# A change to a kernel

A Trainium2 kernel in raw Bass. Each change is traced through the code before it is run; then its result is given, and at the end why.

## The inputs

From the reference program:

~~~python
D_MODEL = 1024
BATCH = 1
SEQ = 1024
DEPTH = 1
CHUNK = 64
CONV_DIM = 512
CONV_WIDTH = 31
SB_HEADS = 8
SB_HEAD_DIM = 64
SB_DIM = SB_HEADS * SB_HEAD_DIM
Q_BLOCK = 128
N_BRANCH = 2
PEER_HEADS = 8
PEER_KEY_DIM = 256
PEER_HALF = PEER_KEY_DIM // 2
N_KEYS = 128
N_EXPERTS = N_KEYS * N_KEYS
PEER_TOPK = 16
TOKEN_BLOCK = 128
LN_EPS = 1e-5
DEEPNORM_ALPHA = (2.0 * DEPTH) ** 0.25
DEEPNORM_BETA = (8.0 * DEPTH) ** -0.25
COL_CONV = 0
COL_Q = COL_CONV + 2 * CONV_DIM
COL_K = COL_Q + SB_DIM
COL_V = COL_K + SB_DIM
COL_GATE = COL_V + SB_DIM
IN_COLS = COL_GATE + N_BRANCH * D_MODEL
kernel_name = "hybrid_conv_stickbreak_peer_deepnorm"
_drawn_inputs = setup_inputs
def setup_inputs(seed: int = 0) -> dict:
    key = jax.random.key(seed)
    ks = jax.random.split(key, 24)
    L, D = DEPTH, D_MODEL
    f32 = jnp.float32
    nrm = lambda k, shape, s: jax.random.normal(k, shape, f32) * s
    x = jax.random.normal(ks[0], (BATCH, SEQ, D), f32)
    w_in = nrm(ks[1], (L, D, IN_COLS), D ** -0.5)
    col_scale = jnp.ones((IN_COLS,), f32).at[COL_V:COL_GATE].set(DEEPNORM_BETA)
    w_in = w_in * col_scale
    b_in = nrm(ks[2], (L, IN_COLS), 0.02)
    conv_w_dw = nrm(ks[3], (L, CONV_WIDTH, CONV_DIM), CONV_WIDTH ** -0.5)
    conv_b_dw = nrm(ks[4], (L, CONV_DIM), 0.02)
    conv_ln_g = 1.0 + nrm(ks[5], (L, CONV_DIM), 0.02)
    conv_ln_b = nrm(ks[6], (L, CONV_DIM), 0.02)
    conv_w_pw2 = nrm(ks[7], (L, CONV_DIM, D), DEEPNORM_BETA * CONV_DIM ** -0.5)
    conv_b_pw2 = nrm(ks[8], (L, D), 0.02)
    sb_w_o = nrm(ks[9], (L, SB_DIM, D), DEEPNORM_BETA * SB_DIM ** -0.5)
    w_out = nrm(ks[10], (L, D, D), DEEPNORM_BETA * D ** -0.5)
    b_out = nrm(ks[11], (L, D), 0.02)
    ln1_g = 1.0 + nrm(ks[12], (L, D), 0.02)
    ln1_b = nrm(ks[13], (L, D), 0.02)
    peer_w_q = nrm(ks[14], (L, D, PEER_HEADS * PEER_KEY_DIM), D ** -0.5)
    peer_keys_1 = nrm(ks[15], (L, PEER_HEADS, N_KEYS, PEER_HALF), PEER_HALF ** -0.5)
    peer_keys_2 = nrm(ks[16], (L, PEER_HEADS, N_KEYS, PEER_HALF), PEER_HALF ** -0.5)
    peer_u = nrm(ks[17], (L, N_EXPERTS, D), D ** -0.5)
    peer_v = nrm(ks[18], (L, N_EXPERTS, D), DEEPNORM_BETA)
    ln2_g = 1.0 + nrm(ks[19], (L, D), 0.02)
    ln2_b = nrm(ks[20], (L, D), 0.02)
    return {"x": x, "w_in": w_in, "b_in": b_in,
            "conv_w_dw": conv_w_dw, "conv_b_dw": conv_b_dw,
            "conv_ln_g": conv_ln_g, "conv_ln_b": conv_ln_b,
            "conv_w_pw2": conv_w_pw2, "conv_b_pw2": conv_b_pw2,
            "sb_w_o": sb_w_o, "w_out": w_out, "b_out": b_out,
            "ln1_g": ln1_g, "ln1_b": ln1_b,
            "peer_w_q": peer_w_q, "peer_keys_1": peer_keys_1, "peer_keys_2": peer_keys_2,
            "peer_u": peer_u, "peer_v": peer_v,
            "ln2_g": ln2_g, "ln2_b": ln2_b}
def setup_inputs(seed=0):
    import zlib
    import numpy as np
    out = dict(_drawn_inputs(seed))
    spreads = {}
    factors = {'b_in': 3.204,
     'conv_b_dw': 3.484,
     'conv_ln_g': 4.199,
     'conv_ln_b': 4.323,
     'conv_b_pw2': 2.834,
     'ln2_g': 2.836,
     'ln2_b': 2.949}
    for name, (base, spread) in spreads.items():
        noise = np.random.default_rng([zlib.crc32(name.encode()), seed]).standard_normal(out[name].shape)
        drawn = base * np.exp(spread * noise) if base else spread * noise
        out[name] = __import__('jax').numpy.asarray(drawn.astype(out[name].dtype))
    for name, factor in factors.items():
        out[name] = (out[name] * factor).astype(out[name].dtype)
    return out
~~~

## The kernel

This version passes the check below. Parts that the changes do not touch are left out, as marked.

~~~python
import math
from contextlib import ExitStack
import concourse.bass as bass
from concourse import mybir
F32 = mybir.dt.float32
F32R = mybir.dt.float32r
BF16 = mybir.dt.bfloat16
U32 = mybir.dt.uint32
ALU = mybir.AluOpType
ACT = mybir.ActivationFunctionType
AX_X = mybir.AxisListType.X
P = 128
D = 1024
S = 1024
# ... lines 15 to 24 left out
PH = 8
NKEY = 128
# ... lines 27 to 43 left out
    def __init__(self, eng, sem, base=0, started=None):
        self.eng, self.sem, self.base, self.n, self.started = eng, sem, base, 0, started
# ... lines 46 to 52 left out
class Again:
    def __init__(self, sem, spent):
        self.sem, self.spent = sem, spent
def wait_again(eng, again, value):
    eng.wait_ge(again.sem, again.spent + value)
# ... lines 58 to 64 left out
DENSE = 2
GB = NB - DENSE
TURNS = GB * PH
STEPS = TOPK // 2
ALONE = 3
# ... lines 70 to 95 left out
SLABS = ([(0, h) for h in range(PH)] + [(0, h) for h in range(ALONE)] + [(1, h) for h in range(PH)]
# ... lines 97 to 104 left out
    b, h = r // PH, head_of(r)
    if b >= BLK:
        return LATE_SLAB + h + (PH if b > BLK and h < ALONE_LATE else 0)
    return PH + h if b > 0 and h < ALONE else h
def slab_alone(i):
    return i < ALONE or LATE_SLAB <= i < LATE_SLAB + ALONE_LATE
def slab_blocks(i):
    if slab_alone(i):
        return 0, 1
    return (1, BLK) if PH <= i < LATE_SLAB or i >= LATE_SLAB + PH else (0, BLK)
def slab_in_turn(t):
    if t <= LATE_SLAB - 3:
        return t + 2
    return t - 30 + LATE_SLAB if 30 <= t < 30 + PH + ALONE_LATE else None
U0 = 32 * STEPS
V_STEPS = 36
U_STEPS = TURNS * STEPS - U0 - V_STEPS
PICK0 = 32 * STEPS
PICK_PARTS = 4
NT = NKEY
# ... lines 125 to 132 stand in the diff
G_STEPS = 24
KEPT = 2
def g_first(o):
    return GROUPS * o // G_STEPS
def g_full(i):
    return G_STEP0 + next(o for o in range(1, G_STEPS + 1) if g_first(o) >= GROUPS // 16 * (i + 1))
def v_chunk(c):
    return (c - KEPT) % (NT // CH)
def v_expert(n):
    return v_chunk(n // CH) * CH + n % CH
def u_first(s):
    return NT * s // U_STEPS
def v_first(v):
    return NT * v // V_STEPS
def w_step(q):
    return U_STEPS + max(v for v in range(V_STEPS) if v_first(v) <= q * HALF_CH)
def dense_head(k):
    return (1 + k // DENSE) % PH
def build(nc, xT_d, x_d, w_proj_d, w_v_d, w_mix_d, w_out_d, slabs_d, uv_d, ut_d, cols_d, bv_d,
          b_out_d, ln1_g_d, ln1_b_d, ln2_g_d, ln2_b_d, g_d, act_d, out_d):
    ctx = ExitStack()
    with ctx:
        def sem(name):
            return ctx.enter_context(nc.semaphore(name))
        LOW, HIGH = 96, 205
        def overlay(name, first, last, dt):
            with ExitStack() as below:
                if first:
                    below.enter_context(nc.sbuf_tensor(name + "_below", [P, first * KB], F32))
                return below.enter_context(nc.sbuf_tensor(name, [P, (last - first) * KB], dt))
        arena_low = overlay("arena_low", 0, LOW, F32)
        arena_high = overlay("arena_high", LOW, HIGH, F32)
        x_hi_bytes = overlay("x_hi_bytes", 64, 80, F32R)
        wv_hi_bytes = overlay("wv_hi_bytes", 80, 96, F32R)
        w_bytes = overlay("w_bytes", 112, 144, F32R)
        branch_w_bytes = overlay("branch_w_bytes", 144, 160, F32R)
# ... lines 169 to 177 stand in the diff
            arena, first = (arena_low, 0) if kib < LOW else (arena_high, LOW)
            flat = arena[:, int((kib - first) * KB):int((kib - first) * KB) + n]
            if len(shape) == 1:
                return flat
            if len(shape) == 2:
                return flat.rearrange("p (a b) -> p a b", b=shape[1])
            return flat.rearrange("p (a b c) -> p a b c", b=shape[1], c=shape[2])
        def halves(ap):
            return ap.rearrange("p (a b) -> p a b", b=HALF)
        kT = at(0, PAIRS, S)
        v_early, v_late = at(16, BLK, HALF), at(56, BLK, HALF)
        q_late = at(48, PAIRS, HALF)
        q_early = at(48, PAIRS, HALF)
        conv_h = [at(40, CC, HALF), at(56, CC, HALF)]
        def v_block(b):
            return v_early[:, b - BLK, :] if b >= BLK else v_late[:, b, :]
        xT = at(160, KD, HALF)
        x_hi_r = x_hi_bytes[:, :].rearrange("p (a b) -> p a b", b=HALF)
        x_lo_r = x_lo_bytes[:, :].rearrange("p (a b) -> p a b", b=HALF)
        w_ring = at(128, 4, KD, P)
# ... lines 198 to 201 left out
        wv_hi_r = wv_hi_bytes[:, :].rearrange("p (a b) -> p a b", b=HALF)
# ... lines 203 to 210 left out
        def split_products(out, w_pair, x_pair, first, last):
            (w_hi, w_lo), (x_hi, x_lo) = w_pair, x_pair
            nc.tensor.matmul(out, w_hi, x_hi, start=first, stop=False)
            nc.tensor.matmul(out, w_hi, x_lo, start=False, stop=False)
            return nc.tensor.matmul(out, w_lo, x_hi, start=False, stop=last)
# ... lines 216 to 250 left out
        stick_late = at(36, S)
        xT_late = at(0, KD, HALF)
        w_mix_late = [at(64, 3 * D), at(76, 3 * D)]
        gate_late = at(36, 2, HALF)
        w_out_late = [at(56, 2, D), at(64, 2, D), at(0, 2, D), at(8, 2, D)]
        ring = at(96, RING, 2 * D)
        store = at(160, BLK - 1, PH, 2 * NKEY)
        ln2_g_bc = at(184, D)
        ln2_b_bc = at(188, D)
        pre2 = at(192, D)
        onehot = at(196, TOPK, 2 * TOPK)
        onehot_row = at(196, HALF)
        cand = at(198, TOPK, TOPK)
        diag = at(199, DIAGS, QUAD)
        live = at(200, 2 * NKEY)
        gates = at(201, BLK * PH, TOPK)
        idx_f = at(203, TOPK)
        top_v = at(203.125, 2, TOPK)
        soft = at(203.25, TOPK)
        two_eyes = at(203.5, 2 * P)
# ... lines 271 to 285 stand in the diff
        d_onehot = at(25, TOPK, 2 * TOPK)
        d_cand = at(27, TOPK, TOPK)
        picks = at(28, DENSE, 3, P)
        picksT = at(25, DENSE, 3, P)
        d_top_v = at(31, 2, TOPK)
        d_top_s = at(31.125, TOPK)
        d_soft = at(31.1875, TOPK)
        d_den, d_rden = at(31.25, 1), at(31.2578125, 1)
        d_top_i = at(31.3125, 2, TOPK).bitcast(U32)
        d_pos = at(31.4375, TOPK).bitcast(U32)
        d_pos_ab = at(31.5, TOPK, 2).bitcast(U32)
        dense_y = [at(64 + 4 * j, D) for j in range(DENSE)]
        def small(name, shape, dt=F32):
            return ctx.enter_context(nc.sbuf_tensor(name, [P] + shape, dt))
        cols = small("cols", [N_COLS])
        q_bias8 = small("q_bias8", [CC])
        ones_row = ctx.enter_context(nc.sbuf_tensor("ones_row", [1, P], F32))
        stats = small("stats", [2, 6])
        mv = small("mv", [2])
        std = small("std", [1])
# ... lines 306 to 322 left out
        ps = ctx.enter_context(nc.psum_tensor("ps", [P, 8, HALF], F32))
        ps_flat = ps[:, :, :].rearrange("p a b -> p (a b)")
        xT_in = [sem(f"xT_in{k}") for k in range(KD)]
        cols_in = sem("cols_in")
        w_in = [sem(f"w_in{j}") for j in range(4)]
# ... lines 328 to 347 left out
        z_done = sem("z_done")
# ... lines 349 to 359 left out
        wbranch_in = [sem(f"wbranch_in{j}") for j in range(4)]
        gates_done = sem("gates_done")
# ... lines 362 to 367 left out
        w_rounded = sem("w_rounded")
        w_split = sem("w_split")
        branch_done = sem("branch_done")
        sigs_ready = sem("sigs_ready")
# ... lines 372 to 391 left out
        q_ready = sem("q_ready")
# ... lines 393 to 439 left out
        values_read = sem("values_read")
        gate_late_psum = sem("gate_late_psum")
        gate_tanh = sem("gate_tanh")
        gate_late_ready = sem("gate_late_ready")
        branch_late = sem("branch_late")
        mix_late_step = sem("mix_late_step")
        mixed_late = sem("mixed_late")
        rows_spread = sem("rows_spread")
        slab_late_in = [Again(wgate_in[i], 16 * KD) for i in range(2)]
        u_in = [Again(xT_in[i], 32 if i < PAIRS else 16) for i in range(USLOTS)]
        u_used = Again(z_done, 32)
        act_ready = Again(rest_done, 32)
        act_stored = [Again(wout_in[i], 16) for i in range(2)]
        d_step = Again(beta_done, 32)
        d_shifted = Again(stick_done, 32)
        d_exp = Again(att_done, 32)
        picked = Again(turned, 32)
        picks_turned = Again(v_done, 4)
        picks_ready = Again(v_read, 4)
        hot_ready = Again(att_kq_done, 32)
# ... lines 460 to 474 stand in the diff
        def query_bank(i):
            return 2 if i < 2 else 4
        def score_bank(i):
            return 5 if slab_alone(i) else 6
        def beside_u(i):
            return i >= LATE_SLAB + 2
        def q_half_bank(i, half):
            return 4 if beside_u(i) else 4 + half
        def pair_bank(i, pair):
            if beside_u(i):
                return 4 if pair else 7
            return 6 + pair
        def y_bank(pb):
            return 0
        spread_rows = [ln2_g_bc, ln2_b_bc, b_out_bc[1], ln1_g_bc[1], ln1_b_bc[1]]
        def rows_at(G):
            early, late = 6 * STEPS, OUT0 - 2
            return {early: [0], early + 1: [1], late: [2], late + 1: [3, 4]}.get(G, [])
        def row_bank(n):
            return 6 if n == 4 else 4
# ... lines 495 to 497 left out
        def _(sp_eng):
            sp_eng.dma_start(w_ring[:, 0, :, :].rearrange("p a b -> p (a b)"), w_proj_d[0, :, :]).then_inc(w_in[0], 16)
            for k in range(KD):
                sp_eng.dma_start(xT[:, k, :], xT_d[:, k, 0, :]).then_inc(xT_in[k], 16)
            sp_eng.dma_start(cols[:, :], cols_d).then_inc(cols_in, 16)
            for j in range(1, 4):
                sp_eng.dma_start(w_ring[:, j, :, :].rearrange("p a b -> p (a b)"), w_proj_d[j, :, :]).then_inc(w_in[j], 16)
            sp_eng.dma_start(w_v, w_v_d).then_inc(wv_in, 16)
            sp_eng.dma_start(bv_early, bv_d.partition_broadcast(P)).then_inc(bv_in, 16)
            with sp_eng.Fori(1, 4) as it:
                for j in range(4):
                    sp_eng.wait_ge(proj_done, (it - 1) * 4 + j + 1)
                    sp_eng.dma_start(w_ring[:, j, :, :].rearrange("p a b -> p (a b)"),
                                     w_proj_d[it * 4 + j, :, :]).then_inc(w_in[j], 16)
            def load_gate(m):
                sp_eng.dma_start(w_gate[:, m % 2, :], w_mix_d[m, :, 0:2 * D]).then_inc(wgate_in[m % 2], 16)
            def load_branch(m):
                sp_eng.dma_start(w_branch[:, m % 4, :], w_mix_d[m, :, 2 * D:3 * D]).then_inc(wbranch_in[m % 4], 16)
# ... lines 516 to 527 left out
            for m in range(2, KD):
                sp_eng.wait_ge(gates_done, 2 * m - 2)
# ... lines 530 to 532 left out
            sp_eng.wait_ge(gates_done, 2 * KD)
# ... lines 534 to 546 left out
            def load_slab(i):
                c, h = SLABS[i]
# ... lines 549 to 551 left out
            def load_slab_late(i, half):
                _, h = SLABS[i]
# ... lines 554 to 572 left out
            def load_part(i):
# ... lines 574 to 580 left out
                sp_eng.dma_start(w_part[i % 4], src).then_inc(w_in[i % 4], 16)
            def load_xT_late(p):
                sp_eng.wait_ge(z_late, 2 * BLK * (p + 1))
                sp_eng.dma_start(xT_late[:, 2 * p:2 * p + 2, :], xT_d[:, 2 * p:2 * p + 2, 1, :]).then_inc(xT_in[p], 16)
            def load_wout_late(q):
                sp_eng.dma_start(w_out_late[q], w_out_d[:, 2 * q:2 * q + 2, :]).then_inc(w_in[q], 16)
# ... lines 587 to 644 left out
            for half in range(2):
                load_slab_late(LATE_SLAB, half)
            load_x(BLK + 3)
            for half in range(2):
                load_slab_late(LATE_SLAB + 1, half)
            def load_u(n):
                if n == 0:
                    sp_eng.wait_ge(score_psum, LATE_SLAB + 1)
                    sp_eng.wait_ge(wout_done, NB)
                if n >= USLOTS:
                    wait_again(sp_eng, u_used, n - USLOTS + 1)
                sp_eng.dma_start(u_slot[n % USLOTS].rearrange("p a b -> p (a b)"), ut_d[n, :, :]).then_inc(u_in[n % USLOTS].sem, 16)
            def store_act(c):
                wait_again(sp_eng, act_ready, CH // 2 * (c + 1))
                sp_eng.dma_start(act_d[c, :, :], act_out[c % 2].rearrange("p a b -> p (a b)")).then_inc(act_stored[c % 2].sem, 16)
            def store_g(i):
                wait_again(sp_eng, g_read, 4 * (i + 1))
                sp_eng.dma_start(g_d[i, :, :], g_out[i % 2].rearrange("p a b -> p (a b)")).then_inc(g_stored[i % 2].sem, 16)
            def load_v(n):
                if n == 0:
# ... lines 665 to 671 stand in the diff
            def load_g(c, part):
                if c == 0 and part == 0:
                    for i in range(2):
                        wait_again(sp_eng, g_stored[i], 16 * 16 // 2)
                if c >= 2:
                    wait_again(sp_eng, w_mul, 2 * c - 2)
                bs, e = slice(8 * part, 8 * part + 8), v_chunk(c) * CH * 16
                src = g_d[bs, :, e:e + CH * 16].rearrange("a p b -> p a b")
                sp_eng.dma_start(g_in[c % 2][:, bs, :], src).then_inc(g_loaded[c % 2].sem, 16)
            def load_act(q):
                if q == 2 * KEPT:
                    for i in range(2):
                        wait_again(sp_eng, act_stored[i], 16 * (NT // CH - KEPT) // 2)
                wait_again(sp_eng, v_used, HALF_CH * (q - 3))
                hs = slice(q % 2 * HALF_CH * DENSE * P, (q % 2 + 1) * HALF_CH * DENSE * P)
                sp_eng.dma_start(act_q[q % 4].rearrange("p a b -> p (a b)"),
                                 act_d[v_chunk(q // 2), :, hs]).then_inc(act_loaded[q % 4].sem, 16)
            for n in range(NT):
                load_u(n)
                for i in range(LATE_SLAB + 2, len(SLABS)):
# ... lines 692 to 704 left out
            for i in range(16):
                if u_first(g_full(i)) + USLOTS >= NT:
# ... lines 707 to 710 left out
            for n in range(NT):
                if n % 4 == 2 and 2 * KEPT <= (n + 6) // 4 < NQ:
                    load_act((n + 6) // 4)
                c, o = divmod(n + 11, CH)
                if o in (0, 4) and 2 <= c < NT // CH:
# ... lines 716 to 718 left out
            for j in range(DENSE):
# ... lines 720 to 764 left out
        def _(pe):
            pe.wait_ge(consts, 6)
            with pe.Fori(0, 4) as it:
                for j in range(4):
                    pe.wait_ge(w1_split, it * 4 + j + 1)
                    pe.wait_ge(psum_read[j], START + it)
                    for k in range(KD):
                        if j == 0:
                            pe.wait_ge(x_split, k + 1)
                        last = split_products(ps[:, 2 * j + 1, :], (w1_hi_r[:, j, k, :], w1_lo_r[:, j, k, :]),
                                              (x_hi_r[:, k, :], x_lo_r[:, k, :]), k == 0, k == KD - 1)
                    last.then_inc(proj_done, 1)
            def value_block(b):
# ... lines 778 to 780 left out
                for k in range(KD):
# ... lines 782 to 784 left out
                    last = split_products(ps[:, j, :], (x_hi_r[:, k, ts], x_lo_r[:, k, ts]),
# ... lines 786 to 841 left out
            def gate_group(n):
                m, g = n // 2, n % 2
                pe.wait_ge(w_split, n + 1)
                if n >= 2:
                    pe.wait_ge(sigs_ready, n - 1)
                for k in range(KD):
                    ws = slice(g * D + k * P, g * D + (k + 1) * P)
                    last = split_products(ps[:, 6 + g, :], (w_hi_r[:, m % 2, ws], w_lo_r[:, m % 2, ws]),
                                          (x_hi_r[:, k, :], x_lo_r[:, k, :]), k == 0, k == KD - 1)
                last.then_inc(gates_done, 1)
# ... lines 852 to 868 left out
            for m in range(KD):
                pe.wait_ge(w_split, 2 * KD + m + 1)
                if m >= 3:
                    pe.wait_ge(mixed, m - 2)
                for y, hi, lo in ((0, conv_hi_r, conv_lo_r), (1, att_hi_r, att_lo_r)):
                    if m == 0 and y == 1:
                        pe.wait_ge(out_read, PAIRS)
                    for k in range(CC):
                        ws = slice(y * HALF + k * P, y * HALF + (k + 1) * P)
                        last = split_products(ps[:, 2 * (m % 3) + y, :], (branch_hi_r[:, m % 4, ws], branch_lo_r[:, m % 4, ws]),
                                              (hi[:, k, :], lo[:, k, :]), k == 0, k == CC - 1)
                last.then_inc(branch_done, 1)
            def wout_mm(pb, k0, k1):
# ... lines 882 to 890 left out
                for k in range(k0, k1):
                    if pb == 0:
                        pe.wait_ge(mixed, k + 1)
                    if c == 1 and k % 2 == 0:
                        pe.wait_ge(w_in[k // 2], (4 + PARTS // 4 + 1) * 16)
# ... lines 896 to 919 left out
            def queries_block(i):
                c, _ = SLABS[i]
# ... lines 922 to 935 left out
            def first_queries():
# ... lines 937 to 939 left out
                def first_scores(half):
                    hs = slice(half * P, (half + 1) * P)
                    pe.wait_ge(q_ready, half + 1)
                    return nc.tensor.matmul(ps[:, 4 + half, 0:NKEY], qT_block[:, half, :], keys[:, hs], start=True, stop=True)
# ... lines 944 to 953 left out
            def queries_chunk(i, half, k0, k1):
                c, _ = SLABS[i]
# ... lines 956 to 958 left out
                if k0 == 0:
# ... lines 960 to 965 left out
                    if q_half_bank(i, half) == q_half_bank(i, 0) and half == 1:
                        pe.wait_ge(q_ready, 2 * i + 1)
# ... lines 968 to 973 left out
            def scores(i):
                c, _ = SLABS[i]
                j0, j1 = slab_blocks(i)
                pe.wait_ge(q_ready, 2 * i + 2)
# ... lines 978 to 981 left out
                elif ALONE < i < LATE_SLAB:
# ... lines 983 to 1026 left out
            def part_columns(i, k0, k1):
                if k0 == 0:
                    pe.wait_ge(w_in[i % 4], (4 + i // 4 + 1) * 16)
# ... lines 1030 to 1040 left out
            def part_values(k):
                i = 2 * PAIRS + k // 2
                if k % 2 == 0:
                    pe.wait_ge(w_in[i % 4], (4 + i // 4 + 1) * 16)
# ... lines 1045 to 1111 left out
            def late_gates(m, g, k0, k1):
# ... lines 1113 to 1116 left out
                for k in range(k0, k1):
                    if m == 0 and g == 0 and k % 2 == 0:
                        pe.wait_ge(xT_in[k // 2], 32)
# ... lines 1120 to 1135 left out
            def beside(t, g):
# ... lines 1137 to 1151 left out
                elif 4 * PAIRS <= k < 4 * PAIRS + KD:
# ... lines 1153 to 1198 left out
            def turn_picks(j):
                pe.wait_ge(score_ready, len(SLABS))
                wait_again(pe, picked, DENSE * PH)
# ... lines 1202 to 1204 left out
            def u_tile(n):
                if n == 0:
                    pe.wait_ge(q_ready, 2 * (LATE_SLAB + 2))
# ... lines 1208 to 1210 left out
                wait_again(pe, u_in[n % USLOTS], 16 * (n // USLOTS + 1))
                o = n % 2 * 2 * P
                for k in range(KD):
                    last = nc.tensor.matmul(ps[:, 5 + n % 4 // 2, o:o + 2 * P], u_slot[n % USLOTS][:, k, :],
                                            x1T[:, BLK - DENSE:BLK, k, :], start=(k == 0), stop=(k == KD - 1),
                                            skip_group_check=True)
                last.then_inc(u_used.sem, 1)
            def g_group(i):
                wait_again(pe, hot_ready, i + 1)
                if i == 0:
                    wait_again(pe, picks_ready, DENSE)
                if i >= 2:
                    wait_again(pe, g_read, i - 1)
                for q in range(4):
                    last = nc.tensor.matmul(ps[:, (4, 7)[i % 2], q * P:(q + 1) * P], hot[:, i % 2, q, 0:P],
                                            hot[:, i % 2, q, P:2 * P], start=True, stop=True, skip_group_check=True)
                last.then_inc(g_psum.sem, 1)
            def v_tile(n):
                if n == 0:
                    wait_again(pe, act_ready, NT // 2)
# ... lines 1231 to 1244 stand in the diff
                    for j in range(DENSE):
                        turn_picks(j)
                if 0 <= s < U_STEPS:
                    for n in range(u_first(s), u_first(s + 1)):
                        u_tile(n)
                o = s - G_STEP0
                if 0 <= o < G_STEPS:
                    for i in range(g_first(o), g_first(o + 1)):
                        g_group(i)
                v = s - U_STEPS
                if 0 <= v < V_STEPS:
                    for n in range(v_first(v), v_first(v + 1)):
                        v_tile(n)
            def select(t, g):
                i = slab_in_turn(t)
                if i is None:
                    return
                if slab_alone(i):
                    if g == (1 if t == 0 else 6):
                        queries_block(i)
# ... lines 1265 to 1312 left out
        def _(act):
            def round_w1(j):
                nc.scalar.activation(w1_hi_r[:, j, :, :], w_ring[:, j, :, :], ACT.Copy).then_inc(w1_rounded, 1)
            act.wait_ge(w_in[0], 16)
            round_w1(0)
            for k in range(KD):
                act.wait_ge(xT_in[k], 16)
                nc.scalar.activation(x_hi_r[:, k, :], xT[:, k, :], ACT.Copy).then_inc(x_rounded, 1)
            for j in range(1, 4):
                act.wait_ge(w_in[j], 16)
# ... lines 1323 to 1327 left out
            def next_w1(it, j):
                if it < 3:
                    act.wait_ge(w_in[j], it * 16 + 32)
# ... lines 1331 to 1347 left out
            for c in range(CC):
                for k in range(2 * c, 2 * c + 2):
                    nc.scalar.activation(wv_hi_r[:, k, :], w_v[:, k, :], ACT.Copy).then_inc(wv_rounded, 1)
# ... lines 1351 to 1353 left out
            def round_w(m):
                act.wait_ge(wgate_in[m % 2], (m // 2 + 1) * 16)
                for g in range(2):
                    nc.scalar.activation(w_hi_r[:, m % 2, g * D:(g + 1) * D], w_gate[:, m % 2, g * D:(g + 1) * D],
                                         ACT.Copy).then_inc(w_rounded, 1)
# ... lines 1359 to 1372 left out
            round_w(0)
            round_w(1)
# ... lines 1375 to 1384 left out
            def weights_out(n, hd):
# ... lines 1386 to 1389 left out
                nc.scalar.activation(att_kq[:, 2 * (n % 2) + hd, 0:w], ps[:, 2 + hd, 0:w],
                                     ACT.Copy).then_inc(att_kq_done, 1)
            def evacuate(p):
                act.wait_ge(av_done, BLK * p + BLK)
                nc.scalar.activation(att_hi_r[:, p, :], ps[:, 4 + p % 2, :], ACT.Copy).then_inc(x_rounded, 1)
            def round_conv(c):
                act.wait_ge(swish_done, c + 1)
                nc.scalar.activation(conv_hi_r[:, c, :], conv_h[1][:, c, :], ACT.Copy).then_inc(x_rounded, 1)
            def round_branch(m):
                act.wait_ge(wbranch_in[m % 4], (m // 4 + 1) * 16)
                if m < 4:
                    act.wait_ge(gates_done, 2 * KD)
                nc.scalar.activation(branch_hi_r[:, m % 4, :], w_branch[:, m % 4, :], ACT.Copy).then_inc(w_rounded, 1)
            def gate_sigmoid(n):
                m, g = n // 2, n % 2
                act.wait_ge(gates_done, n + 1)
                out = mixT[0][:, :, m, :] if g == 0 else gate_sb[:, m, :].rearrange("p (b t) -> p b t", t=P)
                b = m + C_GA + g * KD
                nc.scalar.activation(out, ps[:, 6 + g, :].rearrange("p (b t) -> p b t", t=P), ACT.Sigmoid,
                                     bias=cols[:, b:b + 1]).then_inc(sigs_ready, 1)
            for hd in range(2):
                stick_sigmoids(0, hd)
            for n in range(NU):
# ... lines 1413 to 1421 left out
                if n % 2 == 1 and n // 2 + 2 < KD:
                    round_w(n // 2 + 2)
# ... lines 1424 to 1442 left out
            def x1T_out(pb):
# ... lines 1444 to 1446 left out
                nc.scalar.activation(x1T[:, j, :, :].rearrange("p a b -> p (a b)"),
                                     ps_flat[:, bank * HALF:(bank + 2) * HALF], ACT.Copy).then_inc(x1T_ready, 1)
            def q_block_out(i):
                act.wait_ge(q_psum, 2 * i + 2)
                bank = query_bank(i)
                nc.scalar.activation(qT_block, ps[:, bank:bank + 2, 0:P], ACT.Copy).then_inc(q_ready, 2)
            def q_chunk_out(i, half):
                c, _ = SLABS[i]
                j0, j1 = slab_blocks(i)
                act.wait_ge(q_psum, 2 * i + half + 1)
                nc.scalar.activation(qT_chunk[c][:, half, j0 * P:j1 * P], ps[:, q_half_bank(i, half), j0 * P:j1 * P],
                                     ACT.Copy).then_inc(q_ready, 1)
            def score_out(i):
                c, h = SLABS[i]
# ... lines 1461 to 1464 left out
                if j0 == 0:
# ... lines 1466 to 1468 left out
                    last = nc.scalar.activation(live, src, ACT.Copy)
                if j1 > 1:
                    nc.scalar.activation(store[:, 0, h, :], ps[:, pair_bank(i, 0), 2 * NKEY:4 * NKEY], ACT.Copy)
                    last = nc.scalar.activation(store[:, 1:3, h, :], ps[:, pair_bank(i, 1), :].rearrange("p (a b) -> p a b", b=2 * NKEY),
                                                ACT.Copy)
# ... lines 1474 to 1477 left out
            def expert_weights(t, g, steps):
# ... lines 1479 to 1481 left out
                for s in (s0, s0 + 1):
                    last = nc.scalar.activation(wcol[:, s:s + 1], gcol[:, s:s + 1], ACT.Copy,
                                                scale=gates[:, t % (BLK * PH), s:s + 1])
                steps.link(last)
                for s in (s0, s0 + 1):
                    f = s - DIAGS
                    act.wait_ge(expert_used[f % RING], START + t * 2 + (f // RING + 1 if f >= 0 else 0))
                    nc.scalar.activation(diag[:, s % DIAGS, :], quad_eye, ACT.Copy,
                                         scale=wcol[:, s:s + 1]).then_inc(diag_ready, 1)
            def odd_out(pb):
# ... lines 1492 to 1499 left out
                nc.scalar.activation(pre2.rearrange("p (a b) -> p a b", b=HALF), ps[:, y + 1:y + 4:2, :],
                                     ACT.Copy).then_inc(odd_copied, 1)
                nc.scalar.activation(onehot_row, ps[:, y + 2, :], ACT.Copy).then_inc(odd_copied, 1)
# ... lines 1503 to 1542 left out
            def stick_kq(u, hd, g):
# ... lines 1544 to 1549 left out
                nc.scalar.activation(kq_late[:, hd, 4 * g:4 * g + n // P, :].rearrange("p a b -> p (a b)"), ps[:, 6, 0:n],
                                     ACT.Copy, scale=0.5).then_inc(kq_late_done, 1)
            def stick_out(p):
                act.wait_ge(values_late, 2 * BLK * (p + 1))
                nc.scalar.activation(q_late[:, p, :], ps[:, 7, :], ACT.Copy).then_inc(heads_out, 1)
# ... lines 1555 to 1596 left out
                if MIX0 <= G < MIX0 + MIX_STEPS * KD:
                    m, o = late_mix(G - MIX0)
                    if o in (2, 4):
                        late_sigmoid(m, o // 4)
                j, o = divmod(G - OUT0, 4)
                if 1 <= j <= BLK and o == 0:
                    std1(BLK + j - 1)
                if 1 <= j <= BLK and o == 2:
                    x1T_out(BLK + j - 1)
            def dense_act(n):
                c, i = n // CH, n % CH
                wait_again(act, u_used, n + 2)
                if i == 0 and c >= 2:
                    wait_again(act, act_stored[c % 2], 16 * (c // 2))
                nc.scalar.activation(act_out[c % 2][:, i:i + 2, :].rearrange("p a b -> p (a b)"), ps[:, 5 + n % 4 // 2, :],
                                     ACT.Gelu).then_inc(act_ready.sem, 1)
            def g_group(i):
                wait_again(act, g_psum, i + 1)
                b, q = i // 4, 4 * (i % 4)
                if i % 4 == 0 and b >= 2:
# ... lines 1617 to 1638 stand in the diff
                    wait_again(act, d_shifted, k + 1)
                    nc.scalar.activation(d_soft, d_soft, ACT.Exp, accum_out=d_den).then_inc(d_exp.sem, 1)
                s = G - U0
                if s == G_STEP0:
                    for j in range(DENSE):
                        wait_again(act, picks_turned, j + 1)
                        nc.scalar.activation(picksT[:, j, :, :].rearrange("p b c -> p (b c)"), ps[:, (4, 7)[j], 0:3 * P],
                                             ACT.Copy).then_inc(picks_ready.sem, 1)
                if 0 <= s < U_STEPS:
                    for n in range(u_first(s), u_first(s + 1)):
                        if n % 2 == 1:
                            dense_act(n - 1)
                o = s - G_STEP0
# ... lines 1652 to 1664 stand in the diff
                    return
                if slab_alone(i):
                    if g == (1 if t == 0 else 6):
                        q_block_out(i)
                    if g == (4 if t == 0 else 7):
                        score_out(i)
                    return
                if g == (2 if beside_u(i) else 5):
                    q_chunk_out(i, 0)
                if g == (5 if beside_u(i) else 6):
                    q_chunk_out(i, 1)
                if g == (6 if beside_u(i) else 7):
                    score_out(i)
            def spread_out(n):
                act.wait_ge(rows_psum, n + 1)
                bank = row_bank(n)
                nc.scalar.activation(spread_rows[n], ps_flat[:, bank * HALF:(bank + 2) * HALF],
                                     ACT.Copy).then_inc(rows_spread, 1)
            def x1T_out_half(half):
                act.wait_ge(turned_half, half + 1)
                out = x1T[:, 0, CC * half:CC * half + CC, :].rearrange("p a b -> p (a b)")
                last = nc.scalar.activation(out, ps[:, 4 + half, :], ACT.Copy).then_inc(x1T_half, 1)
# ... lines 1687 to 1694 left out
            for half in range(2):
                hs = slice(half * NKEY, (half + 1) * NKEY)
                act.wait_ge(q_psum, half + 1)
                nc.scalar.activation(qT_block[:, half, :], ps[:, 2 + half, 0:P], ACT.Copy).then_inc(q_ready, 1)
# ... lines 1699 to 1702 left out
                nc.scalar.activation(live[:, hs], ps[:, 4 + half, 0:NKEY],
                                     ACT.Copy).then_inc(x1T_half if half == 0 else score_ready, 1)
# ... lines 1705 to 1736 left out
        def _(dve):
            nc.vector.memset(eps_col[:, :], EPS).then_inc(eps_ready, 1)
            nc.vector.memset(half_col[:, :], 0.5).then_inc(eps_ready, 1)
            def split_w1(i):
                j = i % 4
                dve.wait_ge(w1_rounded, i + 1)
                nc.vector.tensor_tensor(w1_lo_r[:, j, :, :], w_ring[:, j, :, :], w1_hi_r[:, j, :, :].bitcast(F32),
                                        ALU.subtract).then_inc(w1_split, 1)
            split_w1(0)
            for k in range(KD):
                dve.wait_ge(x_rounded, k + 1)
                nc.vector.tensor_tensor(x_lo_r[:, k, :], xT[:, k, :], x_hi_r[:, k, :].bitcast(F32),
                                        ALU.subtract).then_inc(x_split, 1)
# ... lines 1750 to 1778 left out
            def split_values(k):
                dve.wait_ge(wv_rounded, k + 1)
                nc.vector.tensor_tensor(wv_lo_r[:, k, :], w_v[:, k, :], wv_hi_r[:, k, :].bitcast(F32),
                                        ALU.subtract).then_inc(wv_split, 1)
# ... lines 1783 to 1787 left out
            def split_gates(m):
                for g in range(2):
                    gs = slice(g * D, (g + 1) * D)
                    dve.wait_ge(w_rounded, m * 2 + g + 1)
                    nc.vector.tensor_tensor(w_lo_r[:, m % 2, gs], w_gate[:, m % 2, gs], w_hi_r[:, m % 2, gs].bitcast(F32),
                                            ALU.subtract).then_inc(w_split, 1)
            def conv_centre_one(h, bank, c):
                nc.vector.tensor_tensor(conv_h[h][:, c, :], conv_h[h][:, c, :], ps[:, bank, :],
                                        ALU.subtract).then_inc(centred, 1)
# ... lines 1797 to 1840 left out
            def split_heads(p):
                dve.wait_ge(x_rounded, KD + (p if p + 1 < PAIRS else PAIRS - 1 + CC) + 1)
                nc.vector.tensor_tensor(att_lo_r[:, p, :], ps[:, 4 + p % 2, :], att_hi_r[:, p, :].bitcast(F32),
                                        ALU.subtract).then_inc(out_read, 1)
                dve.wait_ge(out_read, p + 1)
                dve.sem_inc(x_split, 1)
            def split_conv(c):
                dve.wait_ge(x_rounded, KD + PAIRS - 1 + c + 1)
                nc.vector.tensor_tensor(conv_lo_r[:, c, :], conv_h[1][:, c, :], conv_hi_r[:, c, :].bitcast(F32),
                                        ALU.subtract).then_inc(x_split, 1)
            def split_branch(m):
                dve.wait_ge(w_rounded, 2 * KD + m + 1)
                nc.vector.tensor_tensor(branch_lo_r[:, m % 4, :], w_branch[:, m % 4, :], branch_hi_r[:, m % 4, :].bitcast(F32),
                                        ALU.subtract).then_inc(w_split, 1)
# ... lines 1855 to 1876 left out
            def mix(m):
# ... lines 1878 to 1880 left out
                dve.wait_ge(sigs_ready, 2 * m + 2)
# ... lines 1882 to 1893 left out
            def norm_centre(tile, g_bc, var_ready, turn):
                dve.wait_ge(var_ready, turn + 1)
                nc.vector.scalar_tensor_tensor(out=tile, in0=tile, scalar=mv[:, 0:1], in1=g_bc, op0=ALU.subtract, op1=ALU.mult)
# ... lines 1897 to 1917 left out
            def x1_norm(pb):
# ... lines 1919 to 1924 left out
                for half in range(2):
                    hs = slice(half * HALF, (half + 1) * HALF)
                    norm_scale(x1[0][:, 0, hs], x_in[0][:, hs], ln1_b_bc[0][:, hs]).then_inc(x1_half, 1)
# ... lines 1928 to 1957 left out
            def topk_pairs(steps, r, k):
# ... lines 1959 to 1967 left out
                if k == 1:
                    nc.vector.tensor_scalar(soft, top_s[:, :], top_s[:, 0:1], None, ALU.subtract).then_inc(shifted, 1)
# ... lines 1970 to 2025 left out
            def dense_finish(j):
                pb, y = GB + j, dense_y[j]
                wait_again(dve, v_used, NT)
# ... lines 2029 to 2036 left out
            def dense_pick(k, part, steps):
                h, j = dense_head(k), k % DENSE
                scores = store[:, BLK - DENSE - 1 + j, h, :]
                if part == 0:
                    dve.wait_ge(score_ready, LATE_SLAB + h + 1 if h >= ALONE_LATE else len(SLABS))
# ... lines 2042 to 2049 left out
                if part == 2:
# ... lines 2051 to 2059 left out
                    nc.vector.tensor_scalar(d_soft, d_top_s, d_top_s[:, 0:1], None, ALU.subtract).then_inc(d_shifted.sem, 1)
# ... lines 2061 to 2076 left out
            def hot_group(i):
                if i == 0:
                    wait_again(dve, picks_ready, DENSE)
                if i >= 2:
                    wait_again(dve, g_psum, i - 1)
                j = i // (P // 4)
                t0 = 4 * i - j * P
                nc.vector.tensor_tensor(hot[:, i % 2, :, 0:P], iota128[:, :].unsqueeze(1).to_broadcast([P, 4, P]),
                                        picksT[:, j, 1, t0:t0 + 4].unsqueeze(2).to_broadcast([P, 4, P]), ALU.is_equal)
                for q in range(4):
                    t = t0 + q
                    last = nc.vector.tensor_scalar(hot[:, i % 2, q, P:2 * P], iota128[:, :], picksT[:, j, 0, t:t + 1],
                                                   picksT[:, j, 2, t:t + 1], ALU.is_equal, ALU.mult)
                last.then_inc(hot_ready.sem, 1)
            def dense(G):
                k, part = divmod(G - PICK0, PICK_PARTS)
                if 0 <= k < DENSE * PH:
                    dense_pick(k, part, pick_steps)
                    if part == 3:
                        dense_pick(k, 4, pick_steps)
                s = G - U0
                o = s - G_STEP0
                if 0 <= o < G_STEPS:
# ... lines 2100 to 2116 stand in the diff
                            wait_again(dve, act_ready, (NT - KEPT * CH + HALF_CH * (q + 1)) // 2)
                        else:
                            wait_again(dve, act_loaded[q % 4], 16 * (q // 4))
                        wait_again(dve, g_loaded[c % 2], 32 * (c // 2 + 1))
                        a = act_q[q % 4].rearrange("p i (b t) -> p i b t", t=16)
                        g4 = g_in[c % 2].rearrange("p b (i t) -> p i b t", t=16)
                        nc.vector.tensor_tensor(a, a, g4[:, q % 2 * HALF_CH:(q % 2 + 1) * HALF_CH, :, :],
                                                ALU.mult).then_inc(w_mul.sem, 1)
            def late_glu(c):
                if c >= 2:
                    dve.wait_ge(conv_late_done, c - 1)
                dve.wait_ge(conv_a_psum, c + 1)
                if c == 0:
                    nc.vector.memset(mean_w[0], 1.0 / CONV).then_inc(consts, 1)
                dve.wait_ge(glu_gate_ready, c + 1)
                nc.vector.scalar_tensor_tensor(out=conv_in_late[c % 2][:, 0:HALF], in0=ps[:, 6, :], scalar=cols[:, C_A + c:C_A + c + 1],
                                               in1=conv_in_late[c % 2][:, 0:HALF], op0=ALU.add, op1=ALU.mult).then_inc(glu_late_done, 1)
                nc.vector.tensor_copy(conv_in_late[c % 2][:, HALF:HALF + PAD], pads[c]).then_inc(pads_late, 1)
                dve.wait_ge(pads_late, c + 1)
            def late_tap(i):
# ... lines 2137 to 2221 left out
            def pick(r, part, steps):
# ... lines 2223 to 2232 left out
                elif part < 6:
# ... lines 2234 to 2277 left out
            for j in range(DENSE):
                dense_finish(j)
def kernel(x, w_in, b_in, conv_w_dw, conv_b_dw, conv_ln_g, conv_ln_b, conv_w_pw2, conv_b_pw2, sb_w_o,
# ... lines 2281 to 2286 left out
    x2, wi, bi = arr(x)[::-1], arr(w_in), arr(b_in)
# ... lines 2288 to 2327 left out
    acts = nc.dram_tensor("acts_dram", (NT // CH, P, CH * DENSE * P), F32).ap()
# ... lines 2329 to 2331 left out
~~~

## The check

Each version is built for the chip and then run in the instruction-level simulator with its race detector on. The run must end, and the outputs must be finite and agree with the reference within bounds. A version can fail by a data race, a semaphore race, a deadlock, NaN or inf, wrong values, a read of memory that it has not written, or a refusal by the build. The simulator fills memory that was never written with NaN and refuses most reads of bytes that still belong to an earlier tile.

## Change 1, to the kernel above

~~~diff
--- before.py
+++ after.py
@@ -125,8 +125,7 @@
 CH = 8
 GROUPS = DENSE * P // 4
 USLOTS = 6
-VSLOTS = 6
-AHEAD = 2
+VSLOTS = 10
 HALF_CH = CH // 2
 NQ = NT // HALF_CH
 G_STEP0 = PICK0 + DENSE * PH * PICK_PARTS - U0
@@ -169,9 +168,6 @@
         branch_x_bytes = overlay("branch_x_bytes", 24, 56, F32R)
         w1_hi_bytes = overlay("w1_hi_bytes", 96, 112, F32R)
         x_lo_bytes = overlay("x_lo_bytes", 160, 176, F32R)
-        w_lo_bytes = overlay("w_lo_bytes", 0, 16, F32R)
-        w_hi2_bytes = overlay("w_hi2_bytes", 48, 64, F32R)
-        v_hi_bytes = overlay("v_hi_bytes", 176, 184, F32R)
         ctx.enter_context(nc.sbuf_tensor("arenas", [P, HIGH * KB], F32))
         def at(kib, *shape):
             n = math.prod(shape)
@@ -271,15 +267,9 @@
         ident = two_eyes[:, 0:P]
         quad_eye = at(204.5, QUAD)
         u_slot = [at(kib, KD, P) for kib in (80, 84, 88, 72, 76, 68)]
-        v_raw = [at(kib, D) for kib in (168, 172, 64, 68, 72, 76)]
-        v_lo_r = ([x_lo_bytes[:, i * D:(i + 1) * D] for i in (2, 3)]
-                  + [x_hi_bytes[:, i * D:(i + 1) * D] for i in range(4)])
-        v_hi_r = ([v_hi_bytes[:, i * D:(i + 1) * D] for i in range(2)]
-                  + [wv_hi_bytes[:, i * D:(i + 1) * D] for i in (3, 0, 1, 2)])
+        v_raw = [at(kib, D) for kib in (168, 172, 176, 180, 64, 92, 68, 72, 76, 80)]
         act_out = [at(8 * i, CH, DENSE * P) for i in range(2)]
         act_q = [at(4 * i, HALF_CH, DENSE * P) for i in range(4)]
-        w_lo_q = [w_lo_bytes[:, i * D:(i + 1) * D].rearrange("p (a b) -> p a b", b=DENSE * P) for i in range(4)]
-        w_hi_q = [w_hi2_bytes[:, i * D:(i + 1) * D].rearrange("p (a b) -> p a b", b=DENSE * P) for i in range(4)]
         g_in = [at(16 + 8 * i, 16, CH * 16) for i in range(2)]
         g_out = [at(168 + 8 * i, NKEY, 16) for i in range(2)]
         hot = at(16, 2, 4, 2 * P)
@@ -460,15 +450,12 @@
         g_psum = Again(av_done, 16)
         g_read = Again(out_read, 4)
         g_stored = [Again(wv_in, 16), Again(bv_in, 16)]
-        v_in = [Again(wbranch_in[i], 32) for i in range(4)] + [Again(xT_in[i], 16) for i in (6, 7)]
-        v_rounded = Again(gates_done, 16)
-        v_lo_done = Again(sigs_ready, 16)
+        v_in = ([Again(wbranch_in[i], 32) for i in range(4)] + [Again(xT_in[i], 16) for i in (6, 7)]
+                + [Again(w_in[i], 128) for i in range(4)])
         v_used = Again(branch_done, 8)
         g_loaded = [Again(wconv_in[i], 64) for i in range(2)]
         act_loaded = [Again(u_in[i].sem, u_in[i].spent + 16 * len(range(i, NT, USLOTS))) for i in range(4)]
         w_mul = Again(mix_step, 8)
-        w_high = Again(w_rounded, 24)
-        w_low = Again(w_split, 24)
         block = ctx.enter_context(nc.Block())
         TOPK_STEPS = 19
         FIRST_STEPS = 22
@@ -665,7 +652,7 @@
                     sp_eng.wait_ge(score_psum, len(SLABS))
                 if n >= VSLOTS:
                     wait_again(sp_eng, v_used, n - VSLOTS + 1)
-                elif n >= 3:
+                elif n >= 6:
                     wait_again(sp_eng, u_used, NT)
                 e = v_expert(n) * P
                 sp_eng.dma_start(v_raw[n % VSLOTS], uv_d[e:e + P, D:2 * D]).then_inc(v_in[n % VSLOTS].sem, 16)
@@ -1231,14 +1218,14 @@
                     wait_again(pe, g_read, GROUPS)
                 q, i = divmod(n, HALF_CH)
                 if i == 0:
-                    wait_again(pe, w_low, q + 1)
-                wait_again(pe, v_lo_done, n + 1)
+                    wait_again(pe, w_mul, q + 1)
+                wait_again(pe, v_in[n % VSLOTS], 16 * (n // VSLOTS + 1))
                 for j in range(DENSE):
                     js = slice(j * P, (j + 1) * P)
                     for h in range(2):
                         hs = slice(h * HALF, (h + 1) * HALF)
-                        last = split_products(ps[:, 4 + 2 * j + h, :], (w_hi_q[q % 4][:, i, js], w_lo_q[q % 4][:, i, js]),
-                                              (v_hi_r[n % VSLOTS][:, hs], v_lo_r[n % VSLOTS][:, hs]), n == 0, n == NT - 1)
+                        last = nc.tensor.matmul(ps[:, 4 + 2 * j + h, :], act_q[q % 4][:, i, js], v_raw[n % VSLOTS][:, hs],
+                                                start=(n == 0), stop=(n == NT - 1))
                 last.then_inc(v_used.sem, 1)
             def dense(s):
                 if s == G_STEP0:
@@ -1617,22 +1604,6 @@
                     wait_again(act, g_stored[b % 2], 16 * (b // 2))
                 nc.scalar.activation(g_out[b % 2][:, :, q:q + 4], ps[:, (4, 7)[i % 2], :].rearrange("p (t a) -> p a t", a=P),
                                      ACT.Copy).then_inc(g_read.sem, 1)
-            def round_v(n):
-                wait_again(act, v_in[n % VSLOTS], 16 * (n // VSLOTS + 1))
-                if n == 3:
-                    wait_again(act, u_used, NT)
-                if n >= VSLOTS:
-                    wait_again(act, v_used, n - VSLOTS + 1)
-                nc.scalar.activation(v_hi_r[n % VSLOTS], v_raw[n % VSLOTS], ACT.Copy).then_inc(v_rounded.sem, 1)
-            def round_w(q):
-                wait_again(act, w_mul, q + 1)
-                if q == 0:
-                    act.wait_ge(q_ready, 2 * len(SLABS))
-                if q == 2:
-                    wait_again(act, u_used, NT)
-                if q >= 4:
-                    wait_again(act, v_used, HALF_CH * (q - 3))
-                nc.scalar.activation(w_hi_q[q % 4], act_q[q % 4], ACT.Copy).then_inc(w_high.sem, 1)
             def dense(G):
                 k, part = divmod(G - PICK0, PICK_PARTS)
                 if 0 <= k < DENSE * PH and part == 3:
@@ -1652,13 +1623,6 @@
                 if 0 <= o < G_STEPS:
                     for i in range(g_first(o), g_first(o + 1)):
                         g_group(i)
-                v = s - U_STEPS
-                if -1 <= v < V_STEPS:
-                    for n in range(v_first(v) + AHEAD if v >= 0 else 0, min(v_first(v + 1) + AHEAD, NT)):
-                        round_v(n)
-                for q in range(NQ):
-                    if s == w_step(q) - 2:
-                        round_w(q)
             def select(t, g):
                 i = slab_in_turn(t)
                 if i is None:
@@ -2100,17 +2064,6 @@
                     for i in range(g_first(o), g_first(o + 1)):
                         hot_group(i)
                 for q in range(NQ):
-                    if s == w_step(q) - 1:
-                        wait_again(dve, w_high, q + 1)
-                        nc.vector.tensor_tensor(w_lo_q[q % 4], act_q[q % 4], w_hi_q[q % 4].bitcast(F32),
-                                                ALU.subtract).then_inc(w_low.sem, 1)
-                v = s - U_STEPS
-                if -1 <= v < V_STEPS:
-                    for n in range(v_first(v) + AHEAD if v >= 0 else 0, min(v_first(v + 1) + AHEAD, NT)):
-                        wait_again(dve, v_rounded, n + 1)
-                        nc.vector.tensor_tensor(v_lo_r[n % VSLOTS], v_raw[n % VSLOTS], v_hi_r[n % VSLOTS].bitcast(F32),
-                                                ALU.subtract).then_inc(v_lo_done.sem, 1)
-                for q in range(NQ):
                     if s == w_step(q) - 2:
                         c = q // 2
                         if q < 2 * KEPT:
~~~

### Trace

1. The hunks, in the diff's order.
   - Constants: `VSLOTS` goes 6 to 10 and `AHEAD` goes.
   - Overlays `w_lo_bytes` (0..16), `w_hi2_bytes` (48..64) and `v_hi_bytes` (176..184) go.
   - `v_raw` becomes ten 4 KiB slots at KiB 168, 172, 176, 180, 64, 92, 68, 72, 76, 80; the `v_lo_r`, `v_hi_r`, `w_lo_q`, `w_hi_q` views go.
   - `v_in` gains `w_in[0..3]` with 128 spent; `v_rounded`, `v_lo_done`, `w_high`, `w_low` go.
   - SP: the `u_used` wait in `load_v` starts at n = 6, not 3.
   - PE: `v_tile` waits on `w_mul` and `v_in`, then issues one fp32 matmul of `act_q` and `v_raw` per bank 4..7.
   - ACT: `round_v`, the second `round_w` and their calls go.
   - DVE: the two subtract loops go.

2. Operands of the new matmul. `act_q[q % 4][:, i, js]` is [128, 128] and `v_raw[...][:, hs]` is [128, 512], both F32 views of the arenas. The output is 512 fp32 values, one 2 KiB bank. The unchanged `u_tile` already multiplies two F32 arena views. Contraction runs over 128 experts on partitions, as in the split form. hi·hi + hi·lo + lo·hi approximates this very product, so the values are no less accurate. Legal, and closed.

3. Accumulation. Banks 4 + 2j + h are 4, 5, 6, 7, one group each, with `start=(n == 0)` and `stop=(n == NT - 1)`. The Trainium skill's PSUM page says `first_mm` clears the written-bits of one bank over the quadrants written; four open groups in four banks do not disturb each other. Do earlier readers of these banks finish before tile 0? U tiles used 5 and 6, read by ACT up to `act_ready` NT // 2 = 64, which `v_tile(0)` waits for. G groups used 4 and 7, covered by `wait_again(pe, g_read, GROUPS)`. The picks in those banks were copied before `picks_ready`, which `g_group(0)` waits for, and `turn_picks` before that waited on `score_ready` for all slabs. The deleted waits carried none of this alone.

4. Who fills `act_q` for PE? `w_mul` is the in-place DVE multiply, and PE waits for `q + 1` at each i == 0. For q = 0..3 the data is the kept chunks: `v_chunk(0)` = 14 in `act_out[0]` (0..8) and `v_chunk(1)` = 15 in `act_out[1]` (8..16), exactly `act_q[0..3]`. DVE waits `act_ready` 58, 60, 62, 64 for those. For q = 4, `load_act` waits `v_used` 4, so tiles 0..3, which read `act_q[0]`, are complete. For q = 31 it waits for 112, the end of quarter 27. Now that PE reads `act_q` itself, this count is still exactly the right one.

5. `g_in`: `load_g(c)` waits `w_mul` 2c − 2, hence quarters 2c − 4 and 2c − 3 of chunk c − 2 have been multiplied. The diff does not alter that.

6. Do the ten slots meet live u slots? `u_slot` holds 80, 84, 88, 72, 76, 68. Slots 0..5 are 168, 172, 176, 180, 64, 92: none is a u slot, so starting the `u_used` wait at 6 fits. Slots 6..9 (68, 72, 76, 80) are u slots, and load 6 waits for `u_used` NT; 7..9 wait likewise. Load 10 waits `v_used` 1, load 127 waits 118, one past tile 117, the previous tenant of slot 7. The matmuls complete in program order by the TensorE page, and tile 0 follows every u tile.

7. Can DMA now hit `g_out[1]` at 176..184 while its store still reads? Previously a load wrote 168 and 172 (`g_out[0]`) and ACT wrote 176..184 after seeing `v_in`. Now loads 2 and 3 write there directly. The body of `load_v` at n = 0 waits only on `score_psum`, so protection must come from SP order. `load_g(0, 0)` waits for 16 * 16 // 2 = 128 more on both `g_stored`, in one loop. The final SP loop issues only c >= 2, so chunk 0's call stands earlier. The call site of `load_v` is left out; but the old load 0 into 168 needed that same wait, and the wait covers both stores together. Loads 2 and 3 come after load 0 on SP. On the printed lines this closes.

8. Who else holds 92..96 and 64..68? Load 0 waits for all `score_psum`, which implies that every late slab's scores have been made, so that slabs, transposed x1 and late norms are finished with. `w_mix_late` and `w_out_late[1]` (64..76, 64..72) are older than `wout_done` NB. The old code wrote 64 by DMA under this condition. At 92 ACT wrote at step U_STEPS; DMA may now write earlier. Tenants from lines 216 to 250 are left out. The printed gelu, pick and g buffers avoid 92..96. `store[0]` ends at 168 and `ln2_g_bc` begins at 184, so the high slots have no neighbour overlap. A small doubt stays at 92.

9. Is 128 the right spent value for `w_in`? Ring loads give 1 + 3 = 4 per semaphore. Parts: the last index is 2 * PAIRS + 3 = 11, so 12 parts give 3 each. `load_wout_late` gives 1. Total 8 × 16 = 128, and PE's `(4 + PARTS // 4 + 1) * 16` = 128 agrees. That last wait precedes `wout_done` NB, which `load_u(0)` needs, so later increments cannot meet it.

10. Do two loads on one `v_in` semaphore overlap? Load 16 uses slot 6 and waits `v_used` 7. Tile 6 first waited for `w_in[0]` to reach 128 + 16. Then tile 16 waits for 32 more. Slots 4 and 5 keep `xT_in[6..7]` at 16 spent, apart from `u_in` (0..5) and `act_loaded` (0..3). The skill's DMA page warns about two in-flight DMAs sharing a count; none do here.

11. Deadlock? SP at n = 10 runs `load_act(4)`, waiting `v_used` 4, with loads 0..9 already requested if `load_v(n)` runs in order; in general it waits n − 6 while loads to n − 1 are out. At n = 5, `load_g(2, 0)` waits `w_mul` 2, which needs kept data and g chunk 0 only. At n = 13, `load_g(3, 0)` waits `w_mul` 4, again kept quarters plus g chunk 1. PE's new waits were already reached through `w_low` and `v_lo_done`; none is added in substance, and every `load_v` threshold falls or stays.

12. Removed blocks. `round_w` of ACT also waited for `q_ready` and `u_used` to guard `w_hi_q` at 48..64 only, a region no longer written. The earlier `round_w(m)` has all printed calls before the deleted redefinition. `w_step` is still used for `w_mul`. `dense_y` at 64 and 68 is written after `v_used` NT, when PE has waited for and read every load there.

13. Weighing. No printed line yields a fault. The riskiest new accesses are the loads into 176..184, closed by `wait_again(sp_eng, g_stored[i], 16 * 16 // 2)`, and the load into 92, closed by `sp_eng.wait_ge(score_psum, len(SLABS))` as far as printed tenants go. What doubt remains is a race there. The forecast is a pass.

Verdict before the run: it passes the check (chance of passing: 88 in 100).

### Result

The version passed the check. It also gave the right result on a Trainium2 chip.

## Why change 1 passed

A near version failed with a data race:

~~~text
RaceCondition: Single-core race (core 0)
READ(arena_low) without proper synchronization with prior op WRITE(arena_low) that updates w_in0 to 144, but this READ only waited on w_in0 >= 128. The prior op is SDMA packets on HWDGE queue of SP (qSPDynamicHW) engines 0,1,2,3,4,5,6,7,8,9,10,11,12,13,14,15 (#302 on engine 0).
Prior Instruction I-640 :  SP DMACopy wait:S[z_done]>=160 out=[dt.float32@arena_low_set+17408:[[24576, 128], [1, 1024]]] in=[dt.float32@uv_dram_set+30934016:[[2048, 128], [1, 1024]]] queue=qSPDynamicHW mode=Copy oob_is_err=True cce_op=AluOpType.bypass single_packet=False ant_dge_precooked=True  update:S[w_in0]+=16
[cut]
~~~

From that version to this one:

~~~diff
--- before.py
+++ after.py
@@ -452,5 +452,5 @@
         g_stored = [Again(wv_in, 16), Again(bv_in, 16)]
         v_in = ([Again(wbranch_in[i], 32) for i in range(4)] + [Again(xT_in[i], 16) for i in (6, 7)]
-                + [Again(w_in[i], 96) for i in range(4)])
+                + [Again(w_in[i], 128) for i in range(4)])
         v_used = Again(branch_done, 8)
         g_loaded = [Again(wconv_in[i], 64) for i in range(2)]
~~~

The tightest place is the reuse of `w_in[0..3]` for slots 6 to 9. `wait_again` adds `again.spent`, so the spent value must equal what the semaphore already holds. `Again(w_in[i], 128)` does this: four ring loads, three part loads and one `load_wout_late` make 8 × 16 = 128.

The near version had 96. Its write at `arena_low` offset 17408 is KiB 68, slot 6. Its source row, (30934016 − 1024) / 2048 = 15104 = 118 × 128, is `v_expert(6)`, so I-640 is load 6. `z_done` >= 160 is 32 + NT, and the load raises `w_in0` to 144. With 96, tile 6 would wait only for 112, which had long been met. The 128 in the message is likely PE's earlier `(4 + PARTS // 4 + 1) * 16` wait. The reader is not named; it is likely tile 6's matmul, the first reader of that load.

With 128, tile 6 waits for 144, the full increment of its own load. The rule comes from the code and the message; the DMA page adds that only the full 16 means the data landed.

The trace in hindsight. The forecast was right. Step 9 decided it: 8 × 16 = 128, confirmed by the message's 144 = 128 + 16.

Step 8 is false in "transposed x1 and late norms are finished with": `u_tile` still reads `x1T[:, BLK - DENSE:BLK, k, :]`, and load 0 has no `u_used` wait. Step 8 is also false in "the high slots have no neighbour overlap": `store` has three blocks of 8 KiB at 160..184, so slots 168 to 180 lie on blocks 1 and 2. The dense picks read these; `picked`, the g groups and `g_stored` then order the loads.

Steps 7, 8 and 11 rested partly on left-out call sites or tenants. The pass settles the doubts at 92 and 176 for the simulator. The chip result was right, which shows no wrong values there.

To carry over. When a change gives new DMA slots to semaphores used earlier, add up every earlier increment on each and require the spent value to equal that total, so that the first wait is met only by its own load. Also check each slot's former tenants and the wait that ends their last read.
